# A change to a kernel

A Trainium2 kernel in raw Bass. Each change is traced through the code before it is run; then its result is given, and at the end why.

## The inputs

From the reference program:

~~~python
D_MODEL = 1024
BATCH = 1
SEQ = 256
DEPTH = 2
HEAD_DIM = 64
N_MIX_HEADS = 12
SWA_KV_HEADS = 3
SWA_WINDOW = 128
DIL_GROUPS = ((128, 1), (512, 4), (2048, 16))
DIL_HEADS = 4
MAX_DIL = 16
N_MEM = 256
MEM_HEADS = 4
BLOCK = 128
N_BUCKETS = 32
MAX_DISTANCE = 2048
D_FF = 3584
N_EXPERTS = 8
TOP_K = 2
EPS = 1e-5
NEG = -1e30
SWA_IN = N_MIX_HEADS * HEAD_DIM + 2 * SWA_KV_HEADS * HEAD_DIM + MEM_HEADS * HEAD_DIM
DIL_IN = len(DIL_GROUPS) * 3 * DIL_HEADS * HEAD_DIM + MEM_HEADS * HEAD_DIM
SWA_CAT = N_MIX_HEADS * HEAD_DIM + MEM_HEADS * HEAD_DIM
DIL_CAT = DIL_HEADS * HEAD_DIM + MEM_HEADS * HEAD_DIM
kernel_name = "hybrid_swa_sink_dilated_moe_trunk"
_drawn_inputs = setup_inputs
def setup_inputs(seed: int = 0) -> dict:
    key = jax.random.key(seed)
    ks = iter(jax.random.split(key, 32))
    f32 = jnp.float32
    n_even, n_odd = (DEPTH + 1) // 2, DEPTH // 2
    def nrm(shape, scale):
        return jax.random.normal(next(ks), shape, f32) * scale
    def gain(shape):
        return 1.0 + nrm(shape, 0.02)
    d = D_MODEL
    return {
        "x": nrm((BATCH, SEQ, d), 1.0),
        "mem": nrm((BATCH, N_MEM, d), 1.0),
        "rel_bias_table": nrm((N_BUCKETS, N_MIX_HEADS), 0.2),
        "mem_norm": gain((d,)),
        "norm_mix": gain((DEPTH, d)),
        "norm_ffn": gain((DEPTH, d)),
        "final_norm": gain((d,)),
        "swa_w_in": nrm((n_even, d, SWA_IN), d ** -0.5),
        "swa_sinks": nrm((n_even, N_MIX_HEADS), 0.5),
        "swa_w_mem_kv": nrm((n_even, d, 2 * MEM_HEADS * HEAD_DIM), d ** -0.5),
        "swa_w_out": nrm((n_even, SWA_CAT, d), SWA_CAT ** -0.5),
        "dil_w_in": nrm((n_odd, d, DIL_IN), d ** -0.5),
        "dil_w_mem_kv": nrm((n_odd, d, 2 * MEM_HEADS * HEAD_DIM), d ** -0.5),
        "dil_w_out": nrm((n_odd, DIL_CAT, d), DIL_CAT ** -0.5),
        "ffn_gate": nrm((n_even, d, D_FF), d ** -0.5),
        "ffn_up": nrm((n_even, d, D_FF), d ** -0.5),
        "ffn_down": nrm((n_even, D_FF, d), D_FF ** -0.5),
        "router": nrm((n_odd, d, N_EXPERTS), d ** -0.5),
        "moe_gate": nrm((n_odd, N_EXPERTS, d, D_FF), d ** -0.5),
        "moe_up": nrm((n_odd, N_EXPERTS, d, D_FF), d ** -0.5),
        "moe_down": nrm((n_odd, N_EXPERTS, D_FF, d), D_FF ** -0.5),
    }
def setup_inputs(seed=0):
    import zlib
    import numpy as np
    out = dict(_drawn_inputs(seed))
    spreads = {}
    factors = {'mem_norm': 6.672,
     'norm_mix': 5.164,
     'final_norm': 7.513,
     'swa_sinks': 6.37,
     'norm_ffn': 3.579}
    for name, (base, spread) in spreads.items():
        noise = np.random.default_rng([zlib.crc32(name.encode()), seed]).standard_normal(out[name].shape)
        drawn = base * np.exp(spread * noise) if base else spread * noise
        out[name] = __import__('jax').numpy.asarray(drawn.astype(out[name].dtype))
    for name, factor in factors.items():
        out[name] = (out[name] * factor).astype(out[name].dtype)
    return out
~~~

## The kernel

This version passes the check below. Parts that the changes do not touch are left out, as marked.

~~~python
from contextlib import ExitStack
import numpy as np
import concourse.bass as bass
from concourse import mybir
F32 = mybir.dt.float32
F32R = mybir.dt.float32r
I32 = mybir.dt.int32
ACT = mybir.ActivationFunctionType
ALU = mybir.AluOpType
AX = mybir.AxisListType
P = 128
D = 1024
SEQ = 256
TILES = SEQ // P
KT = D // P
DFF = 3584
FCH = 512
STEPS = DFF // FCH
FT = FCH // P
NE = 8
HD = 64
NH = 12
MH = 4
ITEMS = NH + MH
NEG = -1e30
LOWEST = -3e38
EPS = 1e-5
RAW = 6
CUT = 3
UNIT = 2048
SWA_IN = 1408
DIL_IN = 2560
MAX_OVER = (2 * SEQ) // (P + 1)
JOBS = NE + MAX_OVER
COLS = JOBS + 1
RLEN = 3 * P
CHUNKS = (
# ... lines 38 to 43 left out
FFN_UNITS = STEPS * 6
def plan_units():
    first, n, ffn = [], 0, None
    for name, _, rows, _ in CHUNKS:
        if name == "di" and ffn is None:
            ffn, n = n, n + FFN_UNITS
        first.append(n)
        n += rows // 4
    return first, ffn, n
FIRST, FFN0, MOE0 = plan_units()
C_SI, C_SO, C_DI, C_DO = 2, 5, 7, 12
ACT_EV = [sum(CHUNKS[i][0] not in ("so", "do") for i in range(c + 1)) for c in range(len(CHUNKS))]
DVE_EV = [sum(2 if CHUNKS[i][0] in ("so", "do") else 1 for i in range(c + 1)) for c in range(len(CHUNKS))]
TR_BANKS = [4, 4, 4, 4, 4, 2, 4]
TR0 = [sum(TR_BANKS[:i]) for i in range(len(TR_BANKS) + 1)]
T_MEM, T_MIX0, T_CAT0, T_FFN0, T_MIX1, T_CAT1, T_ROUTE = range(7)
XT_FREE = [0, FIRST[C_SI], FIRST[C_SO], FFN0, FIRST[C_DI], FIRST[C_DO]]
EV_MOE = TILES * STEPS
def t5_bucket(dist):
    d = np.maximum(dist, 0)
    ratio = np.maximum(d, 1).astype(np.float32) / np.float32(16)
    large = 16 + (np.log(ratio).astype(np.float32) / np.float32(np.log(2048 / 16)) * 16).astype(np.int32)
    return np.where(d < 16, d, np.minimum(large, 31))
def shape_constants():
# ... lines 68 to 81 left out
    for g, (most, dil) in enumerate([(127, 1), (128, 1), (512, 4), (2048, 16)]):
        one[b, g, np.arange(RLEN)] = 1.0
        ok = (dist >= 0) & (dist <= most) & (dist % dil == 0)
        one[32, g] = np.where(ok, 0.0, NEG)
    return c, one
def wait(eng, sem, value):
    if not isinstance(value, int) or value > 0:
        eng.wait_ge(sem, value)
def free(ap, *dims):
    return bass.AP(ap.tensor, ap.offset, [list(ap.ap[0])] + [list(d) for d in dims])
def trunk(nc, x, mem, rel_bias_table, mem_norm, norm_mix, norm_ffn, final_norm, swa_w_in, swa_sinks,
          swa_w_mem_kv, swa_w_out, dil_w_in, dil_w_mem_kv, dil_w_out, ffn_gate, ffn_up, ffn_down, router,
# ... lines 94 to 103 left out
    bias_rows = [nc.dram_tensor(f"bias_rows_{i}", (NH, RLEN), F32, kind="Internal").ap() for i in range(2)]
    ctx = ExitStack()
    with ctx:
        def sb(name, shape, dt=F32, scope=ctx):
            return scope.enter_context(nc.sbuf_tensor(name, shape, dt))
        def sem(name):
            return ctx.enter_context(nc.semaphore(name))
# ... lines 111 to 114 left out
        hn = sb("hn", [P, TILES, D])
        xhi = sb("xhi", [P, KT, SEQ], F32R)
        xlo = sb("xlo", [P, KT, SEQ], F32R)
        gain = sb("gain", [P, 2, D])
        memkv = sb("memkv", [P, 2, TILES, 512])
        mats = sb("mats", [P, 5 * P + 80])
        stats = sb("stats", [P, 64])
        ident, anti, before, ones, iota = (mats[:, i * P:(i + 1) * P] for i in range(5))
        tri, eps, expert_no = mats[:, 640:704], mats[:, 704:705], mats[:, 705:713]
        ssq, std, rstd = stats[:, 0:12], stats[:, 16:28], stats[:, 32:44]
        with ExitStack() as mix:
            proj = sb("proj", [P, TILES, DIL_IN], scope=mix)
            bias = sb("bias", [P, NH, SEQ], scope=mix)
            qk = sb("qk", [P, 2, 512], scope=mix)
            probs = sb("probs", [P, 3, 512], scope=mix)
            probsT = sb("probsT", [P, 2, 512], scope=mix)
            oraw = sb("oraw", [P, TILES, ITEMS, HD], scope=mix)
            sm = sb("sm", [P, 512], scope=mix)
        with ExitStack() as glu:
            thi = sb("thi", [P, FT, SEQ], F32R, scope=glu)
            tlo = sb("tlo", [P, FT, SEQ], F32R, scope=glu)
            silu = sb("silu", [P, TILES, FCH], scope=glu)
            act_h = sb("act_h", [P, TILES, FCH], scope=glu)
# ... lines 138 to 142 left out
            pick = sb("pick", [P, TILES, P], F32R, scope=glu)
            put_next = sb("put_next", [P, SEQ], scope=glu)
            put = sb("put", [P, SEQ], F32R, scope=glu)
            gate_next = sb("gate_next", [P, 1], scope=glu)
            gate = sb("gate", [P, 1], scope=glu)
# ... lines 148 to 158 left out
        ps = ctx.enter_context(nc.psum_tensor("ps", [P, 8, 512], F32))
# ... lines 160 to 169 left out
        chunk_done, ev_act, ev_dve, y0_done = sem("chunk_done"), sem("ev_act"), sem("ev_dve"), sem("y0_done")
        qkT_done, qk_ready, s_done, nmr_done, nm_ready = (
            sem("qkT_done"), sem("qk_ready"), sem("s_done"), sem("nmr_done"), sem("nm_ready"))
        p_ready, pT_done, pT_ready, o_done, o_out = (
            sem("p_ready"), sem("pT_done"), sem("pT_ready"), sem("o_done"), sem("o_out"))
        fexp_in, fexp_out, cat_done = sem("fexp_in"), sem("fexp_out"), sem("cat_done")
        dve_chain = sem("dve_chain")
        g_done, silu_ready, act_ready, t_done, thi_ready, tlo_ready = (
            sem("g_done"), sem("silu_ready"), sem("act_ready"), sem("t_done"), sem("thi_ready"), sem("tlo_ready"))
        zero_set, ffn_added = sem("zero_set"), sem("ffn_added")
        xtf_ready, logit_done, top_in, top_exp, rank_in, rank_done, comb_ready, table_ready = (
            sem("xtf_ready"), sem("logit_done"), sem("top_in"), sem("top_exp"), sem("rank_in"), sem("rank_done"),
            sem("comb_ready"), sem("table_ready"))
        nhi_ready, nlo_ready = sem("nhi_ready"), sem("nlo_ready")
        pick_ready, gx_done, put_done, gxhi, gxlo, put_out, put_now = (
            sem("pick_ready"), sem("gx_done"), sem("put_done"), sem("gxhi"), sem("gxlo"), sem("put_out"),
            sem("put_now"))
        yhi_ready, ylo_ready, sc_done, h_added = sem("yhi_ready"), sem("ylo_ready"), sem("sc_done"), sem("h_added")
        block = ctx.enter_context(nc.Block())
        items = [[], []]
        for i in range(NH):
            items[0].append((i * HD, 768 + i // 4 * HD, 960 + i // 4 * HD))
            base = i // 4 * 768 + i % 4 * HD
            items[1].append((base, base + 256, base + 512))
        for m in range(MH):
            items[0].append((1152 + m * HD, m * HD, 256 + m * HD))
            items[1].append((2304 + m * HD, m * HD, 256 + m * HD))
        def kv(layer, i, t, col):
            src = proj[:, t, col:col + HD] if i < NH else memkv[:, layer, t, col:col + HD]
            return src
        B_U, B_G, B_Y = (0, 1), (2, 3), ((4, 5), (6, 7))
        B_X, B_PUT, B_SC = (6, 7), 3, (1, 3, 6, 7)
        B_LG, B_RANK = (4, 6), 5
        def uses(c, rounds):
            return c // RAW + 1 + rounds
        def token_banks(op, t):
            n = TR_BANKS[op] // TILES
            return [(t * n + i, i) for i in range(n)]
        def part(x3, half, t):
            return x3[:, 4 * half:4 * half + 4, t * P:(t + 1) * P]
        def four(bank):
            return ps[:, bank, :].rearrange("p (k t) -> p k t", k=4)
        K2 = SWA_IN
        def keys_twice(t):
            dst = free(proj[:, t, K2:K2 + 1], (2 * HD, 3), (HD, 2), (1, HD))
            col = 768 - CHUNKS[C_SI + 1][3]
            return dst, free(ps[:, 4 + 2 * ((C_SI + 1) % 2) + t, col:col + 1], (HD, 3), (0, 2), (1, HD))
        def span(c):
            for k, (_, width, rows_, _) in enumerate(CHUNKS):
                if FIRST[k] <= c < FIRST[k] + rows_ // 4:
                    return 4 * width
            return UNIT
        @block.sync
        def _(sp):
            for t in range(TILES):
                sp.dma_start(hn[:, t, :], mem[0, t * P:(t + 1) * P, :]).then_inc(mem_in[t], 16)
            def load(c, rounds, src):
                wait(sp, lo_ready, c + RAW * rounds - RAW + 1)
                dst = raw[:, c % RAW, 0:span(c)].rearrange("p (k f) -> p k f", k=src.shape[-2])
                sp.dma_start(dst, src).then_inc(raw_full[c % RAW], 16)
            def load_chunks(lo, hi):
                for k in range(lo, hi):
                    name, width, rows_, off = CHUNKS[k]
                    for i in range(rows_ // 4):
                        load(FIRST[k] + i, 0, chunk_w[name][:, 4 * i:4 * i + 4, off:off + width])
# ... lines 235 to 276 left out
        def _(pool):
            def load_gain(k):
                if k >= 2:
                    pool.wait_ge(hn_done, 2 * (k - 2) + 2)
                pool.dma_start(gain[:, k % 2, :], bass.AP(gains[k].tensor, gains[k].offset, [[0, P], [1, D]]))\
                    .then_inc(gain_in[k % 2], 16)
            load_gain(0)
            pool.dma_start(sm[:, 496:508], bass.AP(swa_sinks.tensor, swa_sinks.offset, [[0, P], [1, NH]]))\
                .then_inc(sink_in, 16)
            pool.wait_ge(rows_sb, 4)
# ... lines 287 to 289 left out
            pool.wait_ge(rows_out, 64)
            def load_bias(layer):
                b = bias_rows[layer]
                for n in range(3):
                    src = bass.AP(b.tensor, b.offset + 4 * n * RLEN, [[1, P], [RLEN, 4], [1, SEQ]])
                    pool.dma_start(bias[:, 4 * n:4 * n + 4, :], src).then_inc(bias_in, 16)
            load_bias(0)
            load_gain(2)
            load_gain(3)
            pool.wait_ge(s_done, ITEMS)
            load_bias(1)
            load_gain(4)
# ... lines 302 to 305 left out
        def _(act):
# ... lines 307 to 309 left out
            def cut(c, rounds):
                act.wait_ge(raw_full[c % RAW], 16 * uses(c, rounds))
                wait(act, units_done, c + RAW * rounds - CUT + 1)
                act.activation(whi[:, c % CUT, 0:span(c)], raw[:, c % RAW, 0:span(c)], ACT.Copy).then_inc(hi_ready, 1)
            def cut_upto(n):
                while nxt[0] < n:
                    cut(nxt[0], 0)
                    nxt[0] += 1
            def preload(func):
                column = 48 + preloads[0]
                preloads[0] += 1
                act.activation(stats[:, column:column + 1], eps, func)
            def norm_root(k, t, src):
                scratch = h if k == 0 else hn
                act.activation(scratch[:, t, :], src[:, t, :], ACT.Square,
                               accum_out=ssq[:, 2 * k + t:2 * k + t + 1]).then_inc(sq_done, 1)
                act.wait_ge(sq_done, 2 * k + t + 1)
                act.activation(std[:, 2 * k + t:2 * k + t + 1], ssq[:, 2 * k + t:2 * k + t + 1], ACT.Sqrt, bias=eps,
                               scale=1.0 / D).then_inc(std_done, 1)
            def xT_hi(op, t):
                if (op, t) != (T_MIX0, 0):
                    wait(act, units_done, XT_FREE[op])
                for b, half in token_banks(op, t):
                    act.wait_ge(tr_done, TR0[op] + b + 1)
                    act.activation(part(xhi, half, t), four(b), ACT.Copy).then_inc(xhi_ready, 1)
            def chunk_out(c, dst):
                cut_upto(FIRST[c] + CHUNKS[c][2] // 4 + 2)
                act.wait_ge(chunk_done, c + 1)
                if c == C_SI + 1:
                    act.activation(*keys_twice(0), ACT.Copy)
                act.activation(dst, ps[:, 4 + 2 * (c % 2), 0:CHUNKS[c][1]], ACT.Copy).then_inc(ev_act, 1)
            def attention(layer):
                base = ITEMS * layer
                for n in range(ITEMS + 1):
                    if n < ITEMS and n % 2 == 0:
                        pair = (base + n) // 2
                        act.wait_ge(qkT_done, pair + 1)
                        wait(act, s_done, base + n - 2)
                        act.activation(qk[:, pair % 2, :], ps[:, 0, :], ACT.Copy).then_inc(qk_ready, 1)
                    if n >= 1:
                        i = n - 1
                        bank = 3 + (base + i) % 3
                        act.wait_ge(nm_ready, base + i + 1)
                        if i >= NH:
                            act.wait_ge(pT_done, base + i - 2)
                        w0 = P if i < NH else SEQ
                        for qb, (a, b) in enumerate([(0, w0), (w0, w0 + SEQ)]):
                            scores = probs[:, i % 3, a:b] if i < NH else ps[:, bank, a:b]
                            act.activation(probs[:, i % 3, a:b], scores, ACT.Exp,
                                           bias=sm[:, 32 + 16 * qb + i:33 + 16 * qb + i], scale=0.125,
                                           accum_out=sm[:, 64 + 16 * qb + i:65 + 16 * qb + i]).then_inc(p_ready, 1)
                    if n == ITEMS - 1:
                        act.wait_ge(fexp_in, layer + 1)
                        w = 2 * TILES * NH if layer == 0 else TILES * NH
                        act.activation(sm[:, 128:128 + w], sm[:, 128:128 + w], ACT.Exp).then_inc(fexp_out, 1)
            def glu_silu(t, ev, signal, value):
                act.wait_ge(signal, value)
                act.activation(silu[:, t, :], ps[:, B_G[t], :], ACT.Silu).then_inc(silu_ready, 1)
            def glu_thi(t, ev, unit):
                act.wait_ge(t_done, ev + 1)
                wait(act, units_done, unit)
                act.activation(thi[:, :, t * P:(t + 1) * P], ps[:, B_G[t], :].rearrange("p (k t) -> p k t", k=FT),
                               ACT.Copy).then_inc(thi_ready, 1)
            act.wait_ge(const_in, 16)
            preload(ACT.Sqrt)
            for t in range(TILES):
# ... lines 376 to 441 left out
            for t in range(TILES):
                act.wait_ge(ev_dve, DVE_EV[-1] - 2 + 2 * t)
                norm_root(4, t, h)
                for b, half in token_banks(T_ROUTE, t):
                    act.wait_ge(tr_done, TR0[T_ROUTE] + b + 1)
                    act.activation(part(xtf, half, t), four(b), ACT.Copy).then_inc(xtf_ready, 1)
                act.wait_ge(hn_done, 9 + t)
                act.activation(nhi[:, t, :], hn[:, t, :], ACT.Copy).then_inc(nhi_ready, 1)
# ... lines 450 to 455 left out
            def gather_hi(q):
                for b in range(2):
                    act.wait_ge(gx_done, 2 * q + b + 1)
                    act.activation(xhi[:, 4 * b:4 * b + 4, 0:P], four(B_X[b]), ACT.Copy).then_inc(gxhi, 1)
            def gather_put(q):
                act.wait_ge(put_done, q + 1)
                act.activation(put_next[:, :], ps[:, B_PUT, 0:SEQ], ACT.Copy).then_inc(put_out, 1)
                act.activation(gate_next[:, :], ps[:, B_PUT, SEQ:SEQ + 1], ACT.Copy).then_inc(put_out, 1)
            def y_hi(prev):
                act.wait_ge(units_done, prev * FFN_UNITS + FFN_UNITS + MOE0)
                for b in range(2):
                    act.activation(yhi[:, b * 512:(b + 1) * 512], ps[:, B_Y[0][b], :], ACT.Copy, scale=gate[:, 0:1])\
                        .then_inc(yhi_ready, 1)
# ... lines 469 to 504 left out
            with act.Fori(0, middle) as prev:
                expert(prev)
            expert(middle, True)
            preload(ACT.Sqrt)
            y_hi(middle + 1)
# ... lines 510 to 513 left out
        def _(dve):
            nxt = [0]
            chain = [0]
            def link(ins):
                chain[0] += 1
                ins.then_inc(dve_chain, 1)
                dve.wait_ge(dve_chain, chain[0])
            def cut(c, rounds):
                dve.wait_ge(hi_ready, c + RAW * rounds + 1)
                n = span(c)
                dve.tensor_tensor(wlo[:, c % CUT, 0:n], raw[:, c % RAW, 0:n], whi[:, c % CUT, 0:n].bitcast(F32),
                                  ALU.subtract).then_inc(lo_ready, 1)
            def cut_upto(n):
                while nxt[0] < n:
                    cut(nxt[0], 0)
                    nxt[0] += 1
            def norm(k, t, src):
                dve.wait_ge(std_done, 2 * k + t + 1)
                dve.reciprocal(rstd[:, 2 * k + t:2 * k + t + 1], std[:, 2 * k + t:2 * k + t + 1]).then_inc(rstd_done, 1)
                dve.wait_ge(rstd_done, 2 * k + t + 1)
                if k == 1:
                    dve.wait_ge(x_gain_in, 16)
                else:
                    dve.wait_ge(gain_in[k % 2], 16 * (k // 2 + 1 - k % 2))
                dve.scalar_tensor_tensor(hn[:, t, :], src[:, t, :], rstd[:, 2 * k + t:2 * k + t + 1],
                                         gain[:, k % 2, :], ALU.mult, ALU.mult).then_inc(hn_done, 1)
            def xT_lo(op, t):
                for b, half in token_banks(op, t):
                    dve.wait_ge(xhi_ready, TR0[op] + b + 1)
                    dve.tensor_tensor(part(xlo, half, t), four(b), part(xhi, half, t).bitcast(F32), ALU.subtract)\
                        .then_inc(xlo_ready, 1)
            def chunk_out(c, dst):
                cut_upto(FIRST[c] + CHUNKS[c][2] // 4 + 2)
                dve.wait_ge(units_done, FIRST[c] + CHUNKS[c][2] // 4)
                if c == C_SI + 1:
                    dve.tensor_copy(*keys_twice(1))
                dve.tensor_copy(dst, ps[:, 5 + 2 * (c % 2), 0:CHUNKS[c][1]]).then_inc(ev_dve, 1)
            def chunk_add(c, t):
                cols = slice(CHUNKS[c][3], CHUNKS[c][3] + 512)
                if t == 0:
                    dve.wait_ge(chunk_done, c + 1)
                else:
                    dve.wait_ge(units_done, FIRST[c] + CHUNKS[c][2] // 4)
                dve.tensor_tensor(h[:, t, cols], h[:, t, cols], ps[:, 4 + 2 * (c % 2) + t, :], ALU.add)\
                    .then_inc(ev_dve, 1)
            nm = sm[:, 32:64].rearrange("p (q i) -> p q i", q=2)
            den = sm[:, 64:96].rearrange("p (q i) -> p q i", q=2)
            wts = sm[:, 96:128].rearrange("p (q i) -> p q i", q=2)
            def attention(layer, factors, weights):
                base = ITEMS * layer
                for n in range(1, ITEMS + 3):
                    i = n - 1
                    if i < ITEMS:
                        dve.wait_ge(s_done, base + i + 1)
                        bank = 3 + (base + i) % 3
                        w0 = P if i < NH else SEQ
                        if i < NH:
                            wait(dve, pT_done, base + i - 2)
                            if i == 0:
                                dve.wait_ge(bias_in, 48 * (layer + 1))
                        for qb, (a, b) in enumerate([(0, w0), (w0, w0 + SEQ)]):
                            most = sm[:, 16 * qb + i:16 * qb + i + 1]
                            if i < NH:
                                last = dve.tensor_tensor_reduce(probs[:, i % 3, a:b], ps[:, bank, a:b],
                                                                bias[:, i, SEQ - (b - a):SEQ], 1.0, LOWEST,
                                                                ALU.add, ALU.max, most)
                            else:
                                last = dve.tensor_reduce(most, ps[:, bank, a:b], AX.X, ALU.max)
                            last.then_inc(nmr_done, 1)
                        dve.wait_ge(nmr_done, 2 * (base + i + 1))
                        dve.tensor_scalar(free(sm[:, 32 + i:33 + i], (16, 2)), free(sm[:, i:i + 1], (16, 2)), -0.125,
                                          None, ALU.mult).then_inc(nm_ready, 1)
                    i = n - 3
                    if 0 <= i < ITEMS:
                        dve.wait_ge(pT_done, base + i + 1)
                        wait(dve, o_done, base + i - 1)
                        w = 384 if i < NH else 512
                        dve.tensor_copy(probsT[:, i % 2, 0:w], ps[:, 1 + (base + i) % 2, 0:w]).then_inc(pT_ready, 1)
                    if n in (7, 11, 15):
                        g = (n - 7) // 4
                        dve.wait_ge(o_done, 4 * (4 * layer + g + 1))
                        dve.tensor_copy(oraw[:, :, 4 * g:4 * g + 4, :].rearrange("p q i d -> p q (i d)"),
                                        ps[:, 6 + g % 2, :].rearrange("p (q c) -> p q c", q=2)).then_inc(o_out, 1)
                    if n == ITEMS - 1:
                        factors()
                    if n == ITEMS + 1:
                        weights()
                link(dve.reciprocal(wts[:, :, NH:], den[:, :, NH:]))
            def memory_out(layer, t, dst):
                dve.wait_ge(o_done, 4 * (4 * layer + 4))
                dve.tensor_tensor(dst.rearrange("p (i d) -> p i d", i=MH),
                                  ps[:, 7, t * SEQ:(t + 1) * SEQ].rearrange("p (i d) -> p i d", i=MH),
                                  free(sm[:, 108 + 16 * t:109 + 16 * t], (1, MH), (0, HD)), ALU.mult)\
                    .then_inc(cat_done, 1)
            def factors0():
                f = sm[:, 128:152].rearrange("p (q i) -> p q i", q=2)
                es = sm[:, 152:176].rearrange("p (q i) -> p q i", q=2)
                nm2 = sm[:, 176:200].rearrange("p (q i) -> p q i", q=2)
                sink2 = free(sm[:, 256:257], (0, 2), (1, NH))
                dve.wait_ge(sink_in, 16)
                link(dve.tensor_scalar(sm[:, 256:268], sm[:, 496:508], -1.0, None, ALU.mult))
                link(dve.tensor_tensor(nm2, nm[:, :, 0:NH], sink2, ALU.min))
                dve.tensor_tensor(f, nm2, nm[:, :, 0:NH], ALU.subtract)
                dve.tensor_tensor(es, nm2, sink2, ALU.subtract).then_inc(fexp_in, 1)
            def weights0():
                f = sm[:, 128:152].rearrange("p (q i) -> p q i", q=2)
                es = sm[:, 152:176].rearrange("p (q i) -> p q i", q=2)
                tmp = sm[:, 200:224].rearrange("p (q i) -> p q i", q=2)
                dve.wait_ge(fexp_out, 1)
                link(dve.tensor_tensor(tmp, f, den[:, :, 0:NH], ALU.mult))
                link(dve.tensor_tensor(tmp, tmp, es, ALU.add))
                link(dve.reciprocal(tmp, tmp))
                link(dve.tensor_tensor(wts[:, :, 0:NH], f, tmp, ALU.mult))
            def factors1():
                f = sm[:, 128:152].rearrange("p (q g i) -> p q g i", q=2, g=3)
                low = sm[:, 176:184].rearrange("p (q i) -> p q i", q=2)
                link(dve.tensor_tensor(low, nm[:, :, 0:4], nm[:, :, 4:8], ALU.min))
                link(dve.tensor_tensor(low, low, nm[:, :, 8:12], ALU.min))
                for g in range(3):
                    last = dve.tensor_tensor(f[:, :, g, :], low, nm[:, :, 4 * g:4 * g + 4], ALU.subtract)
                last.then_inc(fexp_in, 1)
            def weights1():
                f = sm[:, 128:152].rearrange("p (q g i) -> p q g i", q=2, g=3)
                tmp = sm[:, 200:224].rearrange("p (q g i) -> p q g i", q=2, g=3)
                tot = sm[:, 184:192].rearrange("p (q i) -> p q i", q=2)
                dve.wait_ge(fexp_out, 2)
                link(dve.tensor_tensor(sm[:, 200:224].rearrange("p (q i) -> p q i", q=2),
                                       sm[:, 128:152].rearrange("p (q i) -> p q i", q=2), den[:, :, 0:NH], ALU.mult))
                link(dve.tensor_tensor(tot, tmp[:, :, 0, :], tmp[:, :, 1, :], ALU.add))
                link(dve.tensor_tensor(tot, tot, tmp[:, :, 2, :], ALU.add))
                link(dve.reciprocal(tot, tot))
                for g in range(3):
                    last = dve.tensor_tensor(wts[:, :, 4 * g:4 * g + 4], f[:, :, g, :], tot, ALU.mult)
                link(last)
            def glu_mul(t, ev):
                dve.wait_ge(silu_ready, ev + 1)
                dve.tensor_tensor(act_h[:, t, :], ps[:, B_U[t], :], silu[:, t, :], ALU.mult).then_inc(act_ready, 1)
            def glu_tlo(t, ev):
                dve.wait_ge(thi_ready, ev + 1)
                dve.tensor_tensor(tlo[:, :, t * P:(t + 1) * P], ps[:, B_G[t], :].rearrange("p (k t) -> p k t", k=FT),
                                  thi[:, :, t * P:(t + 1) * P].bitcast(F32), ALU.subtract).then_inc(tlo_ready, 1)
# ... lines 655 to 669 left out
            for t in range(TILES):
                dve.tensor_tensor(hn[:, t, 0:NH * HD].rearrange("p (i d) -> p i d", i=NH), oraw[:, t, 0:NH, :],
                                  free(sm[:, 96 + 16 * t:97 + 16 * t], (1, NH), (0, HD)), ALU.mult)
                memory_out(0, t, hn[:, t, NH * HD:])
            for t in range(TILES):
                xT_lo(T_CAT0, t)
# ... lines 676 to 704 left out
            def ffn_add(t):
                if t == 0:
                    dve.wait_ge(y0_done, 1)
                else:
                    dve.wait_ge(units_done, FFN0 + FFN_UNITS)
                for b in range(2):
                    dve.tensor_tensor(h[:, t, b * 512:(b + 1) * 512], h[:, t, b * 512:(b + 1) * 512],
                                      ps[:, B_Y[t][b], :], ALU.add).then_inc(ffn_added, 1)
# ... lines 713 to 722 left out
            for t in range(TILES):
                link(dve.tensor_tensor(oraw[:, t, 0:NH, :], oraw[:, t, 0:NH, :],
                                       free(sm[:, 96 + 16 * t:97 + 16 * t], (1, NH), (0, HD)), ALU.mult))
                o = oraw[:, t, :, :].rearrange("p i d -> p (i d)")
                link(dve.tensor_tensor(hn[:, t, 0:256], o[:, 0:256], o[:, 256:512], ALU.add))
                dve.tensor_tensor(hn[:, t, 0:256], hn[:, t, 0:256], o[:, 512:NH * HD], ALU.add)
                memory_out(1, t, hn[:, t, 256:512])
            for t in range(TILES):
# ... lines 731 to 741 left out
            def n_lo(t):
                dve.wait_ge(nhi_ready, t + 1)
                dve.tensor_tensor(nlo[:, t, :], hn[:, t, :], nhi[:, t, :].bitcast(F32), ALU.subtract)\
                    .then_inc(nlo_ready, 1)
# ... lines 746 to 764 left out
            dve.tensor_scalar(sel, rank, 2.0, None, ALU.is_lt).then_inc(rank_in, 1)
            dve.tensor_tensor(ex, l3, free(top, (1, 2), (0, NE)), ALU.subtract).then_inc(top_in, 1)
            n_lo(1)
            dve.wait_ge(rank_in, 1)
# ... lines 769 to 777 left out
            def combine_gates():
                dve.wait_ge(top_exp, 1)
                link(dve.tensor_tensor(ex, ex, sel.rearrange("p (t e) -> p t e", t=2), ALU.mult))
                link(dve.tensor_reduce(tot, ex, AX.X, ALU.add))
                link(dve.reciprocal(tot, tot))
                link(dve.tensor_tensor(comb[:, :, 0:NE], ex, free(tot, (1, 2), (0, NE)), ALU.mult))
                dve.tensor_scalar(over, rt[:, 576:584], float(P), None, ALU.is_gt).then_inc(comb_ready, 1)
# ... lines 785 to 810 left out
            def build_pick(q):
                wait(dve, put_done, q)
                for t in range(TILES):
                    dve.tensor_scalar(pick[:, t, :], iota, pos[:, t, bass.ds(q, 1)], None, ALU.is_equal)\
                        .then_inc(pick_ready, 1)
            def gather_lo(q):
                for b in range(2):
                    dve.wait_ge(gxhi, 2 * q + b + 1)
                    dve.tensor_tensor(xlo[:, 4 * b:4 * b + 4, 0:P], four(B_X[b]),
                                      xhi[:, 4 * b:4 * b + 4, 0:P].bitcast(F32), ALU.subtract).then_inc(gxlo, 1)
            def y_lo(prev):
                for b in range(2):
                    dve.wait_ge(yhi_ready, 2 * prev + 1 + b)
                    dve.scalar_tensor_tensor(ylo[:, b * 512:(b + 1) * 512], ps[:, B_Y[0][b], :], gate[:, 0:1],
                                             yhi[:, b * 512:(b + 1) * 512].bitcast(F32), ALU.mult, ALU.subtract)\
                        .then_inc(ylo_ready, 1)
            def add_scattered(prev):
                for n in range(4):
                    dve.wait_ge(sc_done, 4 * prev + 1 + n)
                    t, b = n // 2, n % 2
                    dve.tensor_tensor(h[:, t, b * 512:(b + 1) * 512], h[:, t, b * 512:(b + 1) * 512],
                                      ps[:, B_SC[n], :], ALU.add).then_inc(h_added, 1)
            def step(rs, last=False):
                for i in range(4):
                    cut(MOE0 + i, rs)
                glu_mul(0, rs + EV_MOE)
                cut(MOE0 + 4, rs)
                if last:
                    glu_tlo(0, rs + EV_MOE)
                cut(MOE0 + 5, rs)
                if not last:
                    glu_tlo(0, rs + EV_MOE)
            def expert(prev=None, final=False):
# ... lines 844 to 864 left out
                if final:
                    step(job * STEPS + STEPS - 1, True)
                if first:
                    table_of_jobs()
# ... lines 869 to 877 left out
            with dve.Fori(0, middle) as prev:
                expert(prev)
            expert(middle, True)
            y_lo(middle + 1)
            add_scattered(middle + 1)
# ... lines 883 to 885 left out
        def _(pe):
            def three(dst, ahi, alo, bhi, blo, start, stop):
                pe.matmul(dst, ahi, bhi, start=start, stop=False)
                pe.matmul(dst, ahi, blo, start=False, stop=False)
                return pe.matmul(dst, alo, bhi, start=False, stop=stop)
            def keep_warm(bank, n):
                for _ in range(n):
                    pe.matmul(ps[:, bank, 0:SEQ], ident, mats[:, 0:SEQ], start=True, stop=True)
            def transpose_x(op, t):
                turned = op in (T_CAT0, T_CAT1)
                for b, half in token_banks(op, t):
                    for j in range(4):
                        kt = 4 * half + j
                        dst, src = ps[:, b, j * P:(j + 1) * P], hn[:, t, kt * P:(kt + 1) * P]
                        if turned:
                            last = pe.matmul(dst, src, anti, start=True, stop=True)
                        else:
                            last = pe.transpose(dst, src, ident)
                    last.then_inc(tr_done, 1)
            def norm_transposed(k, op, t):
                pe.wait_ge(hn_done, 2 * k + t + 1)
                transpose_x(op, t)
            def chunk(c, op=None, between=None):
# ... lines 909 to 917 left out
                for step, (i, t) in enumerate(order):
                    u = FIRST[c] + i
                    pe.wait_ge(lo_ready, u + 1)
                    if op is not None:
                        pe.wait_ge(xlo_ready, TR0[op] + t * n_units + i + 1)
                    dst = ps[:, 4 + 2 * (c % 2) + t, 0:width]
                    for j in range(4):
                        kt = 4 * i + j
                        cols = slice(j * width, (j + 1) * width)
                        last = three(dst, xhi[:, kt, t * P:(t + 1) * P], xlo[:, kt, t * P:(t + 1) * P],
                                     whi[:, u % CUT, cols], wlo[:, u % CUT, cols], kt == 0, kt == 4 * n_units - 1)
                    if t == TILES - 1:
                        last.then_inc(units_done, 1)
                    elif i == n_units - 1:
                        last.then_inc(chunk_done, 1)
                    if step == 0 and between is not None:
                        between()
            def attention(layer):
                base = ITEMS * layer
                for n in range(ITEMS + 4):
                    if n < ITEMS and n % 2 == 0:
                        q, k, _ = items[layer][n]
                        wait(pe, qk_ready, (base + n) // 2)
                        for t in range(TILES):
                            pe.matmul(ps[:, 0, t * P:(t + 1) * P], proj[:, t, q:q + 2 * HD], anti, start=True,
                                      stop=True)
                        for t in range(TILES):
                            if layer == 0 and n < NH:
                                keys = proj[:, t, K2 + n // 4 * 2 * HD:K2 + (n // 4 + 1) * 2 * HD]
                            else:
                                keys = proj[:, t, k:k + 2 * HD] if n < NH else memkv[:, layer, t, k:k + 2 * HD]
                            last = pe.transpose(ps[:, 0, SEQ + t * P:SEQ + (t + 1) * P], keys, ident)
                        last.then_inc(qkT_done, 1)
                    if n == 0:
                        keep_warm(1, 2)
                    i = n - 1
                    if 0 <= i < ITEMS:
                        pair = (base + i) // 2
                        half = slice(i % 2 * HD, (i % 2 + 1) * HD)
                        pe.wait_ge(qk_ready, pair + 1)
                        wait(pe, p_ready, 2 * (base + i - 2))
                        bank = 3 + (base + i) % 3
                        w0 = P if i < NH else SEQ
                        for qb in range(TILES):
                            nk = w0 if qb == 0 else SEQ
                            dst = ps[:, bank, qb * w0:qb * w0 + nk]
                            last = pe.matmul(dst, qk[half, pair % 2, qb * P:(qb + 1) * P],
                                             qk[half, pair % 2, SEQ:SEQ + nk], start=True, stop=True)
                        last.then_inc(s_done, 1)
                        if i < 2:
                            keep_warm(1, 1 + i)
                    i = n - 3
                    if 0 <= i < ITEMS:
                        pe.wait_ge(p_ready, 2 * (base + i + 1))
                        wait(pe, pT_ready, base + i - 1)
                        for j in range(3 if i < NH else 4):
                            last = pe.transpose(ps[:, 1 + (base + i) % 2, j * P:(j + 1) * P],
                                                probs[:, i % 3, j * P:(j + 1) * P], ident)
                        last.then_inc(pT_done, 1)
                    i = n - 4
                    if 0 <= i < ITEMS:
                        pe.wait_ge(pT_ready, base + i + 1)
                        wait(pe, o_out, 3 * layer + max(i // 4 - 1, 0))
                        v = items[layer][i][2]
                        blocks = [[0], [0, 1]] if i < NH else [[0, 1], [0, 1]]
                        j = 0
                        for qb in range(TILES):
                            for m in blocks[qb]:
                                c0 = qb * SEQ + i % 4 * HD
                                last = pe.matmul(ps[:, 6 + (base + i) // 4 % 2, c0:c0 + HD],
                                                 probsT[:, i % 2, j * P:(j + 1) * P], kv(layer, i, m, v),
                                                 start=m == 0, stop=m == blocks[qb][-1])
                                j += 1
                        last.then_inc(o_done, 1)
            def in_tile(c, rounds, t, bank, half):
                for j in range(4):
                    kt = 4 * half + j
                    cols = slice(j * FCH, (j + 1) * FCH)
                    last = three(ps[:, bank[t], :], xhi[:, kt, t * P:(t + 1) * P], xlo[:, kt, t * P:(t + 1) * P],
                                 whi[:, c % CUT, cols], wlo[:, c % CUT, cols], kt == 0, kt == KT - 1)
                return last
            def unit_in(c, rounds, tiles, bank, half, first_tile_done=None):
                pe.wait_ge(lo_ready, c + RAW * rounds + 1)
                for t in range(tiles):
                    last = in_tile(c, rounds, t, bank, half)
                    if first_tile_done is not None and t == 0:
                        last.then_inc(first_tile_done, 1)
                last.then_inc(units_done, 1)
            def out_tile(c, t, half, final):
                for j in range(2):
                    ft = 2 * half + j
                    for b in range(2):
                        cols = slice(j * D + b * 512, j * D + b * 512 + 512)
                        last = three(ps[:, B_Y[t][b], :], thi[:, ft, t * P:(t + 1) * P],
                                     tlo[:, ft, t * P:(t + 1) * P], whi[:, c % CUT, cols], wlo[:, c % CUT, cols],
                                     False, final and half == 1 and j == 1)
                return last
            def unit_out(c, rounds, tiles, half, final=False):
                pe.wait_ge(lo_ready, c + RAW * rounds + 1)
                for t in range(tiles):
                    last = out_tile(c, t, half, final)
                last.then_inc(units_done, 1)
            def hidden_t(t, ev):
                pe.wait_ge(act_ready, ev + 1)
                for j in range(FT):
                    last = pe.transpose(ps[:, B_G[t], j * P:(j + 1) * P], act_h[:, t, j * P:(j + 1) * P], ident)
                last.then_inc(t_done, 1)
            def products_in(c, rounds, tiles, ev=None):
                for i in range(2):
                    unit_in(c + i, rounds, tiles, B_U, i)
                if ev is not None:
                    pe.wait_ge(tlo_ready, ev)
                unit_in(c + 2, rounds, tiles, B_G, 0)
                unit_in(c + 3, rounds, tiles, B_G, 1, g_done if tiles > 1 else None)
            def clear_y(tiles):
                for t in range(tiles):
                    for b in range(2):
                        pe.matmul(ps[:, B_Y[t][b], :], zero[:, 0:P], zero[:, :], start=True, stop=False)
            pe.wait_ge(const_in, 16)
            for t in range(TILES):
                norm_transposed(0, T_MEM, t)
            keep_warm(7, 4)
            chunk(0, T_MEM)
            def x_transposed():
                for t in range(TILES):
                    norm_transposed(1, T_MIX0, t)
# ... lines 1044 to 1048 left out
            for g in range(4):
                n = NH if g == 0 else 4
                heads = table[:, 0:NH] if g == 0 else table[:, 4 * g - 4:4 * g]
                last = pe.matmul(ps[0:n, g, 0:RLEN], heads, onehot[:, g, :], start=True, stop=True)
            last.then_inc(rows_mm, 1)
            for c in range(C_SI + 1, C_SO):
                chunk(c)
            pe.wait_ge(rows_sb, 4)
            keep_warm(1, 2)
            pe.wait_ge(ev_act, ACT_EV[C_SO - 1])
            pe.wait_ge(ev_dve, DVE_EV[C_SO - 1])
            attention(0)
            def mixed_transposed(layer, op, t):
                pe.wait_ge(cat_done, 2 * layer + t + 1)
                transpose_x(op, t)
            mixed_transposed(0, T_CAT0, 0)
# ... lines 1065 to 1067 left out
            for t in range(TILES):
                for i in range(2):
# ... lines 1070 to 1072 left out
                    if t == 1:
                        last.then_inc(units_done, 1)
                    elif i == 0:
                        norm_transposed(2, T_FFN0, 1)
            unit_in(FFN0 + 2, 0, TILES, B_G, 0)
# ... lines 1078 to 1088 left out
            for t in range(TILES):
                pe.wait_ge(tlo_ready, EV_MOE - 1 + t)
                for i in range(2):
                    u = FFN0 + FFN_UNITS - 2 + i
                    pe.wait_ge(lo_ready, u + 1)
                    last = out_tile(u, t, i, True)
                    if t == 1:
                        last.then_inc(units_done, 1)
                    elif i == 1:
                        last.then_inc(y0_done, 1)
            norm_transposed(3, T_MIX1, 0)
            chunk(C_DI, T_MIX1, lambda: norm_transposed(3, T_MIX1, 1))
            for c in range(C_DI + 1, C_DO):
                chunk(c)
            keep_warm(1, 2)
            pe.wait_ge(ev_act, ACT_EV[C_DO - 1])
            pe.wait_ge(ev_dve, DVE_EV[C_DO - 1])
            attention(1)
            keep_warm(2, 2)
            mixed_transposed(1, T_CAT1, 0)
            keep_warm(2, 3)
            pe.wait_ge(ev_act, ACT_EV[C_DO - 1])
            pe.wait_ge(ev_dve, DVE_EV[C_DO - 1])
# ... lines 1112 to 1140 left out
            pe.matmul(ps[:, B_RANK, NE:2 * NE], ones, sel[0], start=True, stop=False)
            pe.matmul(ps[:, B_RANK, NE:2 * NE], before, sel[1], start=False, stop=True).then_inc(rank_done, 1)
            pe.matmul(ps[:, B_RANK + 2, 0:NE], ones, sel[0], start=True, stop=False)
            pe.matmul(ps[:, B_RANK + 2, 0:NE], ones, sel[1], start=False, stop=True).then_inc(rank_done, 1)
            def gather(q):
                pe.wait_ge(pick_ready, 2 * q + 2)
                for kt in range(KT):
                    dst = ps[:, B_X[kt // 4], kt % 4 * P:(kt % 4 + 1) * P]
                    for n, (t, part) in enumerate([(t, part) for t in range(TILES) for part in (nhi, nlo)]):
                        last = pe.matmul(dst, part[:, t, kt * P:(kt + 1) * P], pick[:, t, :], start=n == 0, stop=n == 3)
                    if kt % 4 == 3:
                        last.then_inc(gx_done, 1)
            def gather_put(q):
                for t in range(TILES):
                    pe.transpose(ps[:, B_PUT, t * P:(t + 1) * P], pick[:, t, :].bitcast(F32), ident)
                pe.wait_ge(comb_ready, 1)
                for t in range(TILES):
                    last = pe.matmul(ps[:, B_PUT, SEQ:SEQ + 1], pick[:, t, :].bitcast(F32), comb[:, t, bass.ds(q, 1)],
                                     start=t == 0, stop=t == 1)
                last.then_inc(put_done, 1)
            def scatter(prev, final=False):
# ... lines 1162 to 1170 left out
                for n in range(4):
                    t, b = n // 2, n % 2
                    pe.matmul(ps[:, B_SC[n], :], put[:, t * P:(t + 1) * P], ylo[:, b * 512:(b + 1) * 512],
                              start=False, stop=True).then_inc(sc_done, 1)
            def expert(prev=None, final=False):
                first = prev is None
# ... lines 1177 to 1217 left out
_INS = ["x", "mem", "rel_bias_table", "mem_norm", "norm_mix", "norm_ffn", "final_norm", "swa_w_in", "swa_sinks",
        "swa_w_mem_kv", "swa_w_out", "dil_w_in", "dil_w_mem_kv", "dil_w_out", "ffn_gate", "ffn_up", "ffn_down",
        "router", "moe_gate", "moe_up", "moe_down"]
def kernel(**inputs):
# ... lines 1222 to 1227 left out
    args = [nc.dram_tensor(f"in_{name}", a.shape, mybir.dt.from_np(a.dtype), kind="ExternalInput").ap()
            for name, a in arrays.items()]
    out = nc.dram_tensor("out_trunk", (1, SEQ, D), F32, kind="ExternalOutput").ap()
# ... lines 1231 to 1234 left out
~~~

## The check

Each version is built for the chip and then run in the instruction-level simulator with its race detector on. The run must end, and the outputs must be finite and agree with the reference within bounds. A version can fail by a data race, a semaphore race, a deadlock, NaN or inf, wrong values, a read of memory that it has not written, or a refusal by the build. The simulator fills memory that was never written with NaN and refuses most reads of bytes that still belong to an earlier tile.

## Change 1, to the kernel above

~~~diff
--- before.py
+++ after.py
@@ -200,6 +200,10 @@
         B_U, B_G, B_Y = (0, 1), (2, 3), ((4, 5), (6, 7))
         B_X, B_PUT, B_SC = (6, 7), 3, (1, 3, 6, 7)
         B_LG, B_RANK = (4, 6), 5
+        B_O = 7
+        O_OUTS = NH // 2
+        def score_bank(i):
+            return 3 + i % 4
         def uses(c, rounds):
             return c // RAW + 1 + rounds
         def token_banks(op, t):
@@ -348,7 +352,7 @@
                         act.activation(qk[:, pair % 2, :], ps[:, 0, :], ACT.Copy).then_inc(qk_ready, 1)
                     if n >= 1:
                         i = n - 1
-                        bank = 3 + (base + i) % 3
+                        bank = score_bank(i)
                         act.wait_ge(nm_ready, base + i + 1)
                         if i >= NH:
                             act.wait_ge(pT_done, base + i - 2)
@@ -565,7 +569,7 @@
                     i = n - 1
                     if i < ITEMS:
                         dve.wait_ge(s_done, base + i + 1)
-                        bank = 3 + (base + i) % 3
+                        bank = score_bank(i)
                         w0 = P if i < NH else SEQ
                         if i < NH:
                             wait(dve, pT_done, base + i - 2)
@@ -589,21 +593,22 @@
                         wait(dve, o_done, base + i - 1)
                         w = 384 if i < NH else 512
                         dve.tensor_copy(probsT[:, i % 2, 0:w], ps[:, 1 + (base + i) % 2, 0:w]).then_inc(pT_ready, 1)
-                    if n in (7, 11, 15):
-                        g = (n - 7) // 4
-                        dve.wait_ge(o_done, 4 * (4 * layer + g + 1))
-                        dve.tensor_copy(oraw[:, :, 4 * g:4 * g + 4, :].rearrange("p q i d -> p q (i d)"),
-                                        ps[:, 6 + g % 2, :].rearrange("p (q c) -> p q c", q=2)).then_inc(o_out, 1)
+                    if n % 2 == 1 and 0 <= n - 5 < NH:
+                        g = (n - 5) // 2
+                        dve.wait_ge(o_done, base + 2 * (g + 1))
+                        dve.tensor_copy(oraw[:, :, 2 * g:2 * g + 2, :].rearrange("p q i d -> p q (i d)"),
+                                        ps[:, B_O, g % 2 * SEQ:(g % 2 + 1) * SEQ].rearrange("p (q c) -> p q c", q=2))\
+                            .then_inc(o_out, 1)
                     if n == ITEMS - 1:
                         factors()
                     if n == ITEMS + 1:
                         weights()
                 link(dve.reciprocal(wts[:, :, NH:], den[:, :, NH:]))
             def memory_out(layer, t, dst):
-                dve.wait_ge(o_done, 4 * (4 * layer + 4))
-                dve.tensor_tensor(dst.rearrange("p (i d) -> p i d", i=MH),
-                                  ps[:, 7, t * SEQ:(t + 1) * SEQ].rearrange("p (i d) -> p i d", i=MH),
-                                  free(sm[:, 108 + 16 * t:109 + 16 * t], (1, MH), (0, HD)), ALU.mult)\
+                dve.wait_ge(o_done, ITEMS * (layer + 1))
+                dve.tensor_tensor(dst.rearrange("p (h i d) -> p h i d", h=2, i=2),
+                                  free(ps[:, B_O, t * P:t * P + 1], (SEQ, 2), (HD, 2), (1, HD)),
+                                  free(sm[:, 108 + 16 * t:109 + 16 * t], (2, 2), (1, 2), (0, HD)), ALU.mult)\
                     .then_inc(cat_done, 1)
             def factors0():
                 f = sm[:, 128:152].rearrange("p (q i) -> p q i", q=2)
@@ -951,21 +956,22 @@
                     if n == 0:
                         keep_warm(1, 2)
                     i = n - 1
-                    if 0 <= i < ITEMS:
+                    if 0 <= i < ITEMS and i % 2 == 0:
                         pair = (base + i) // 2
-                        half = slice(i % 2 * HD, (i % 2 + 1) * HD)
                         pe.wait_ge(qk_ready, pair + 1)
                         wait(pe, p_ready, 2 * (base + i - 2))
-                        bank = 3 + (base + i) % 3
                         w0 = P if i < NH else SEQ
                         for qb in range(TILES):
                             nk = w0 if qb == 0 else SEQ
-                            dst = ps[:, bank, qb * w0:qb * w0 + nk]
-                            last = pe.matmul(dst, qk[half, pair % 2, qb * P:(qb + 1) * P],
-                                             qk[half, pair % 2, SEQ:SEQ + nk], start=True, stop=True)
-                        last.then_inc(s_done, 1)
-                        if i < 2:
-                            keep_warm(1, 1 + i)
+                            for k in range(2):
+                                half = slice(k * HD, (k + 1) * HD)
+                                dst = ps[:, score_bank(i + k), qb * w0:qb * w0 + nk]
+                                last = pe.matmul(dst, qk[half, pair % 2, qb * P:(qb + 1) * P],
+                                                 qk[half, pair % 2, SEQ:SEQ + nk], start=True, stop=True)
+                                if qb == TILES - 1:
+                                    last.then_inc(s_done, 1)
+                        if i == 0:
+                            keep_warm(1, 3)
                     i = n - 3
                     if 0 <= i < ITEMS:
                         pe.wait_ge(p_ready, 2 * (base + i + 1))
@@ -977,14 +983,14 @@
                     i = n - 4
                     if 0 <= i < ITEMS:
                         pe.wait_ge(pT_ready, base + i + 1)
-                        wait(pe, o_out, 3 * layer + max(i // 4 - 1, 0))
+                        wait(pe, o_out, O_OUTS * layer + max(i // 2 - 1, 0))
                         v = items[layer][i][2]
                         blocks = [[0], [0, 1]] if i < NH else [[0, 1], [0, 1]]
                         j = 0
                         for qb in range(TILES):
                             for m in blocks[qb]:
-                                c0 = qb * SEQ + i % 4 * HD
-                                last = pe.matmul(ps[:, 6 + (base + i) // 4 % 2, c0:c0 + HD],
+                                c0 = i // 2 % 2 * SEQ + qb * P + i % 2 * HD
+                                last = pe.matmul(ps[:, B_O, c0:c0 + HD],
                                                  probsT[:, i % 2, j * P:(j + 1) * P], kv(layer, i, m, v),
                                                  start=m == 0, stop=m == blocks[qb][-1])
                                 j += 1
~~~

### Trace

1. The diff, hunk by hunk.
- Constants: `B_O = 7`, `O_OUTS = 6`, `score_bank(i) = 3 + i % 4`, which gives banks 3 to 6.
- ACT attention: the score bank becomes `score_bank(i)`.
- DVE attention, scores: the same bank change.
- DVE attention, outputs: copies into `oraw` go from three groups of four items (banks 6 and 7) to six groups of two, read from halves of bank 7; `o_out` now rises 6 per layer.
- `memory_out`: waits `o_done >= 16*(layer+1)` and reads bank 7 in a new layout.
- PE scores: two items per odd `n`, in two banks, with `s_done` raised at `qb == 1`; `keep_warm(1, 3)` once.
- PE outputs: `o_out` wait recounted; destination is bank 7 with `c0 = i//2%2*256 + qb*128 + i%2*64`.

2. Score banks, reuse. PE at n=5 writes items 4 and 5 into banks 3 and 4, last held by items 0 and 1. It has `wait(pe, p_ready, 2 * (base + i - 2))`, which is 4: both exponentials of items 0 and 1. The DVE reads of those banks precede `nm_ready`, which ACT awaits before `p_ready`. At n=15, items 14 and 15 use banks 5 and 6, and p_ready 24 covers items 0 to 11, so items 10 and 11 are finished. In layer 1, item 0 uses bank 3, and `ev_act` and `ev_dve` are awaited first for banks 4 to 7. That p_ready line closes reuse.

3. Can DVE read scores too early? It waits `s_done >= base+i+1`. The order is qb0/k0, qb0/k1, qb1/k0 (+1), qb1/k1 (+1), so count i+1 means item i has both blocks. The Trainium skill's page "TensorE: Matmul & The Clock Gate" states that matmuls complete in program order. The k=0 and k=1 matmuls sit on different 64-row halves of the array, but write banks score_bank(i) and score_bank(i+1), so two row halves never meet in one bank within a pair. Closed.

4. `qk` reuse. ACT at even n writes `qk[pair%2]` after `s_done >= base+n-2`. The slot last held items n-4 and n-3, covered by that count. Closed.

5. Deadlock, first trips. PE n=1 needs qk_ready 1; ACT n=0 gives it after qkT_done 1. PE n=3 scores items 2 and 3 (qk_ready 2, from ACT n=2, which needs qkT_done 2 and s_done 0), then awaits p_ready 2, given by ACT n=1 after DVE's nm_ready 1. PE n=4 needs p_ready 4 and pT_ready 1. PE n=5 needs p_ready 4 and qk_ready 3; ACT n=4 reaches the latter after item 2's exponential, whose nm_ready comes from DVE n=3 with pT_done 0. DVE n=5 needs s_done 5 and pT_done 3 (PE n=5), then o_done 2 (PE n=5, item 1, whose pT_ready 2 came from DVE n=4). PE n=8, item 4, needs o_out 1, given at DVE n=5. Middle: PE n=12, item 8, needs o_out 3, from g=2 at DVE n=9. Last: item 14 needs o_out 6, from g=5 at DVE n=15, while PE reaches it at n=18; g=5 itself needs o_done 12, from PE n=15. No cycle.

6. Output layout. Item i of half h = i//2%2 goes to h*256 + qb*128 + (i%2)*64. The copy views columns g%2*256 onward as q=2, c=128, and writes `oraw[:, q, 2g:2g+2, :]`, which is 128 values per q. These agree. Values of n with `n % 2 == 1 and 0 <= n - 5 < NH` are 5, 7, 9, 11, 13, 15, so g runs 0 to 5 and all 12 items are copied. Layer 1's offset `O_OUTS * layer` is 6, the true count.

7. `memory_out`. Items 12 and 13 have half 0, items 14 and 15 half 1. Input strides (256,2),(64,2),(1,64) from column t*128 match. Weights start at 96+12+16t with strides (2,2),(1,2),(0,64), giving items 12..15. Only one tensor input is in PSUM. The o_done counts 16 and 32 equal the old ones. Closed.

8. Accumulation bits in bank 7. Each `start=True` clears the whole bank's bits in the written quadrants. Does this break an open sum? Every qb group is one matmul or two consecutive ones (m=0 then m=1), so no other start falls between them. Completed data in the other half stays, since only bits are cleared. Closed on values.

9. Overwriting a half. Item 4 writes half 0 after o_out 1, the copy of g=0. Item 6 writes half 1 after o_out 2. Items 12 and 13 wait for 5, so g=4 of half 0 is out. Byte ranges are protected.

10. Bank 7 as a whole: what orders PE's writes of one half against DVE's read of the other? PE n=6, item 2, has `pe.wait_ge(pT_ready, base + i + 1)` (3) and `wait(pe, o_out, O_OUTS * layer + max(i // 2 - 1, 0))`, which is 0. DVE n=5 issues the `probsT` copy for item 2, raising pT_ready to 3, and only then the copy `ps[:, B_O, g % 2 * SEQ:...]` for g=0. So the very increment that releases PE comes just before DVE's read of bank 7. PE's wait for p_ready 8 at n=6 (for the item 3 transposes) comes from ACT for item 3, whose nm_ready is raised at DVE n=4, before that copy. Nothing makes PE await the g=0 copy until item 4.

11. The same pairing in mid run: item 6 writes half 1 with o_out 2 only, while DVE n=9 copies g=2 from half 0 after raising pT_ready to 7. It recurs for every group, and item 14 is the only even item after a copied group that waits for every prior copy (o_out 6). Item 12 waits for 5 while g=5 is read from half 1.

12. Is this hazard new? The old code put groups into `ps[:, 6 + (base + i) // 4 % 2, ...]`, alternating banks, so a copy out of bank 6 ran beside writes to bank 7. The Trainium skill, "PSUM — Partial Sum Buffer", says TensorE writing and VectorE reading one bank in the same quadrant at once raises PSUM_COLLISION even on disjoint columns, with wrong data mostly reaching the reader. Both accesses cover all 128 partitions, so every quadrant is shared. Halves of one bank are no separation.

13. Remaining places: `keep_warm(1, 3)` at n=1 precedes the first bank 1 transposes at n=3 and follows the rows_sb wait, so it is clean. `score_bank` reaches bank 6, which outputs no longer use.

14. Weighing. Values, counts and byte reuse hold, and no deadlock shows. The unordered PE write and DVE read of bank 7, first met at item 2 of layer 0, stand open in nearly every group. The forecast is a data race in the form of a PSUM bank conflict; the remaining doubt is whether the detector treats disjoint columns of a bank as conflicting.

Verdict before the run: it fails with a data race (chance of passing: 25 in 100).

### Result

The version failed with a data race.

~~~text
PsumBankConflict: PSUM bank conflict (core 0): PE WRITE(ps) and the earlier DVE READ(ps) both use PSUM bank 7, partitions 0-31, and nothing orders them: the earlier instruction is DVE instruction #64 and engine PE is only synchronized with DVE instructions through #63.
Prior Instruction I-1454 : DVE TensorCopy wait:S[o_done]>=2 out=[dt.float32@oraw_set:[[2048, 128], [1024, 2], [1, 128]]] in=[dt.float32@ps_set+3584:[[4096, 128], [1, 256]]]  update:S[o_out]++1
Current Instruction I-2820 :  PE Matmult wait:S[pT_ready]>=3 out=[dt.float32@ps_set+3840:[[4096, 128], [1, 64]]] in=[dt.float32@proj_set+960:[[5120, 128], [1, 64]], dt.float32@probsT_set:[[1024, 128], [1, 128]]] start_tensor_calc=True stop_tensor_calc=True tile_size=(128, 128) tile_position=(0, 0) 
~~~

## Trying a fix

Step 10 found it. Instruction #64, I-1454, is the g=0 copy from column 0 of bank 7 (offset 3584); I-2820 is item 2's write at offset 3840, admitted by pT_ready 3 and an o_out wait of 0. Each new pair must await every earlier pair's copy.

~~~diff
--- before.py
+++ after.py
@@ -984,5 +984,5 @@
                     if 0 <= i < ITEMS:
                         pe.wait_ge(pT_ready, base + i + 1)
-                        wait(pe, o_out, O_OUTS * layer + max(i // 2 - 1, 0))
+                        wait(pe, o_out, O_OUTS * layer + min(i // 2, O_OUTS))
                         v = items[layer][i][2]
                         blocks = [[0], [0, 1]] if i < NH else [[0, 1], [0, 1]]
~~~

Item 2 now awaits o_out 1, item 4 awaits 2, and items 12 to 15 await 6; layer 1 adds 6. Copy g needs o_done 2g+2 from PE at n=2g+5, and PE waits for it only at n=2g+6, so no cycle arises. The cap of 6 matches the copies made. The remaining risk is a second fault hidden behind this one, in the new score banks or in left-out lines after attention. Chance of passing: 87 in 100.

The patched version passed the check.

The run confirms that the new `o_out` counts order the message's pair and the later ones, without deadlock or a second fault in the simulator; the patched version was not run on a chip. The patch cures the fault and adds no order beyond the bank rule. It gives up the overlap of each copy with the output writes of the next pair's first item, so the two halves no longer buffer against each other. The four score banks and the paired scores stay.

## Why change 1 failed

Two engines that use one PSUM bank in the same quadrant must be ordered whatever columns they touch. The rule is in the message and in the Trainium skill's page "PSUM — Partial Sum Buffer". Before the change, groups of four items alternated between banks 6 and 7, so a wait that lagged one group behind was enough: the writes it let through went to the other bank.

A chip can be harmed too: by that page an overlap in time raises `PSUM_COLLISION` and mostly gives the reader wrong data. Not run on a chip.

The trace in hindsight. The forecast was right, with the right cause. Steps 10 and 12 decided it: the first found the write released ahead of the copy, the second supplied the bank rule.

One detail of step 11 is false: "item 14 is the only even item after a copied group that waits for every prior copy". Item 0 of layer 1 waits for 6 * 1 + 0 = 6, all six copies of layer 0. The race does not depend on it. The last sentence of step 10, "Nothing makes PE await the g=0 copy until item 4", is false too: item 3, at PE n=7, waits for `pT_ready` 4, which DVE raises at n=6, after the group 0 copy in its in-order queue. Item 2 stays unordered, so the forecast stands.

The first result settles the doubt left in step 14: the checker does treat disjoint columns of one bank as a conflict. The trace named no second fault, and the patched version, which changes one wait, showed none.

To carry over. When a change packs double-buffered PSUM regions into halves of one bank, check that each TensorE write is ordered against every VectorE or ScalarE access to that bank and quadrant, including accesses to the other half. A semaphore raised by the instruction just before the read does not cover the read.
